# A change to a kernel

A Trainium2 kernel in raw Bass. Each change is traced through the code before it is run; then its result is given, and at the end why.

## The inputs

From the reference program:

~~~python
D_MODEL = 1024
BATCH = 1
SEQ = 512
DEPTH = 2
N_META = 16
N_EVEN = (DEPTH + 1) // 2
N_ODD = DEPTH // 2
S5_WIDTH = D_MODEL // 2
S5_GROUP = 16
S5_GROUPS = S5_WIDTH // S5_GROUP
S5_STATE = 64
S5_DT_MIN = 0.001
S5_DT_MAX = 0.1
SB_HEAD_DIM = 64
SB_WIDTH = D_MODEL // 2
SB_HEADS = SB_WIDTH // SB_HEAD_DIM
SB_BLOCK = 128
HG_WIDTH = D_MODEL
HG_DK = 128
HG_HEADS = HG_WIDTH // HG_DK
HG_DV = HG_WIDTH // HG_HEADS
HG_CHUNK = 64
D_FF = 4 * D_MODEL
IN_AB = S5_WIDTH + 3 * SB_WIDTH
IN_C = 4 * HG_WIDTH
ALPHA = (2.0 * DEPTH) ** 0.25
BETA = (8.0 * DEPTH) ** -0.25
LN_EPS = 1e-5
RMS_EPS = 1e-6
kernel_name = 'hybrid_s5_stickbreak_hgrn2_deepnorm_meta'
~~~

The reference program's inputs, by name, type and shape:

~~~text
x: float32 [1, 512, 1024]
meta: float32 [16, 1024]
w_in_ab: float32 [1, 1024, 2048]
s5_lam_re: float32 [1, 32, 64]
s5_lam_im: float32 [1, 32, 64]
s5_log_dt: float32 [1, 32]
s5_b_re: float32 [1, 32, 64, 16]
s5_b_im: float32 [1, 32, 64, 16]
s5_c_re: float32 [1, 32, 16, 64]
s5_c_im: float32 [1, 32, 16, 64]
s5_d: float32 [1, 32, 16]
s5_w_glu: float32 [1, 512, 512]
s5_b_glu: float32 [1, 512]
w_out_ab: float32 [1, 1024, 1024]
w_in_c: float32 [1, 1024, 4096]
hgrn_gamma: float32 [2, 1024]
hgrn_norm_g: float32 [1, 1024]
w_out_c: float32 [1, 1024, 1024]
ln_mix_g: float32 [2, 1024]
ln_mix_b: float32 [2, 1024]
mlp_w_up: float32 [2, 1024, 4096]
mlp_b_up: float32 [2, 4096]
mlp_w_down: float32 [2, 4096, 1024]
mlp_b_down: float32 [2, 1024]
ln_mlp_g: float32 [2, 1024]
ln_mlp_b: float32 [2, 1024]
~~~

## The kernel

This version passes the check below. Parts that the changes do not touch are left out, as marked.

~~~python
from contextlib import ExitStack
import concourse.bass as bass
from concourse import mybir
ALU = mybir.AluOpType
ACT = mybir.ActivationFunctionType
F32 = mybir.dt.float32
F32R = mybir.dt.float32r
I32 = mybir.dt.int32
P = 128
D = 1024
KC = D // P
SEQ, NMETA = 512, 16
L = SEQ + NMETA
LH = L // 2
LPAD = 640
LEAD = 112
# ... lines 17 to 22 left out
NBLK = 5
NPAIR = 4
# ... lines 25 to 34 left out
    for name, slots, tiles in [
        ("uqk", 6, 12), ("v", 2, 2 * NBLK), ("glu", 1, 4), ("out_ab", 4, 8),
        ("up00", 8, 16), ("down00", 8, 8), ("up01", 8, 16), ("down01", 8, 8),
        *layer1, ("g", 4, 8), ("out_c", 4, 8),
        ("up10", 8, 16), ("down10", 8, 8), ("up11", 8, 16), ("down11", 8, 8),
    ]:
# ... lines 41 to 52 left out
    for name, (_, _, _, tiles) in STAGES.items():
# ... lines 54 to 56 left out
            table.append((by, count[by]))
    return table
# ... lines 59 to 64 stand in the diff
    def step(self, ins):
        ins.then_inc(self.sem, 1)
        self.count += 1
    def settle(self):
        self.eng.wait_ge(self.sem, self.count)
def trunk(nc, x, meta, w_in_ab, s5_lam_re, s5_lam_im, s5_log_dt, s5_b_re, s5_b_im, s5_c_re, s5_c_im,
          s5_d, s5_w_glu, s5_b_glu, w_out_ab, w_in_c, hgrn_gamma, hgrn_norm_g, w_out_c,
          ln_mix_g, ln_mix_b, mlp_w_up, mlp_b_up, mlp_w_down, mlp_b_down, ln_mlp_g, ln_mlp_b, out):
    with ExitStack() as ctx:
        def sb(name, shape, dt=F32, where=ctx):
            return where.enter_context(nc.sbuf_tensor(name, shape, dt))
        def sem(name):
            return ctx.enter_context(nc.semaphore(name))
# ... lines 78 to 86 left out
        hh = sb("hh", [P, KC, LEAD + L], F32R)[:, :, LEAD:]
        hl = sb("hl", [P, KC, LEAD + L], F32R)[:, :, LEAD:]
# ... lines 89 to 96 left out
        ident = sb("ident", [P, P])
# ... lines 98 to 103 left out
        uqk = sb("uqk", [P, 12, L], F32, m0)
        v0 = sb("v0", [P, NBLK, 512], F32, m0)
# ... lines 106 to 120 left out
        meta_tok = sb("meta_tok", [NMETA, D], F32, m0x)
# ... lines 122 to 124 left out
        vq = sb("vq", [P, 4, 4, NCH], F32, m0a)
        m0a.close()
# ... lines 127 to 140 stand in the diff
        def carve(src, at, shape):
            n = 1
# ... lines 143 to 146 left out
        ga, ge = tmq[:, 0, :], tmq[:, 1, :]
# ... lines 148 to 158 left out
        on = kd
# ... lines 160 to 167 left out
        same = sb("same", [P, P], F32, m1)
# ... lines 169 to 176 left out
        m2.close()
        m3 = ExitStack()
# ... lines 179 to 191 stand in the diff
            b = 2 * ((STAGES[name][2] + t) % 2)
            return pb[:, b, :] if name in TOK else pb[:, b:b + 2, 0:LH]
        def halves(ap):
            return ap.rearrange("p (a c) -> p a c", a=2)
        def cols(name, ap):
            return ap[:, NMETA:L] if name in TOK else halves(ap)
# ... lines 198 to 211 left out
        consts = sem("consts")
        att_consts = sem("att_consts")
# ... lines 214 to 220 left out
        mix_ready = sem("mix_ready")
# ... lines 222 to 256 left out
        s5_y = sem("s5_y")
        ge_in = sem("ge_in")
        ge_gate = sem("ge_gate")
        ge_step = sem("ge_step")
# ... lines 261 to 275 stand in the diff
        hmask = sem("hmask")
        f_ln = sem("f_ln")
# ... lines 278 to 392 left out
        def _(pool):
            def low(c):
                if c < NSLOTS:
                    pool.wait_ge(w_hi, c + 1)
                    pool.tensor_tensor(wl[:, c % RING, :], raw[:, c % RING, :],
                                       wh[:, c % RING, :].bitcast(F32), ALU.subtract).then_inc(w_lo, 1)
# ... lines 399 to 402 left out
            def lows_ln(n):
# ... lines 404 to 420 left out
                if n < 3:
                    for m in range(KC):
                        pool.wait_ge(ln_out, 8 * n + m + 1)
                        pool.wait_ge(ln_hi, 8 * n + m + 1)
                        pool.tensor_tensor(flat(name, hl[:, m, :]), flat(name, h[:, m, :]),
                                           flat(name, hh[:, m, :].bitcast(F32)), ALU.subtract).then_inc(ready, 1)
            pool.memset(ident[:, :], 0.0).then_inc(consts, 1)
            pool.wait_ge(consts, 1)
# ... lines 429 to 448 stand in the diff
                pool.wait_ge(bt_turned, q)
# ... lines 450 to 454 left out
                decays(pool, q)
# ... lines 456 to 472 stand in the diff
                pool.wait_ge(ge_step, i * 5 + 1)
                pool.tensor_scalar(ga[:, :], ga[:, :], 0.044715, 1.0, ALU.mult, ALU.add).then_inc(ge_step, 1)
                pool.wait_ge(ge_step, i * 5 + 2)
                pool.tensor_tensor(ga[:, :], ga[:, :], y, ALU.mult).then_inc(ge_step, 1)
                pool.wait_ge(ge_step, i * 5 + 3)
                pool.tensor_scalar(ga[:, :], ga[:, :], -GATE_MAX / 1.5957691216057308, None, ALU.max).then_inc(ge_in, 1)
                pool.wait_ge(ge_gate, i + 1)
                pool.tensor_tensor(y, y, ge[:, :], ALU.mult).then_inc(ge_step, 1)
                pool.wait_ge(ge_step, i * 5 + 4)
                pool.tensor_copy(hh[:, i, :], y).then_inc(ge_step, 1)
                pool.wait_ge(ge_step, i * 5 + 5)
                pool.tensor_tensor(hl[:, i, :], y, hh[:, i, :].bitcast(F32), ALU.subtract).then_inc(y_ready, 1)
# ... lines 485 to 490 left out
            pool.affine_select(out=same[:, :], in_=same[:, :], compare_op=ALU.is_ge, fill=0.0,
                               base=0, pattern=[[1, P]], channel_multiplier=-1).then_inc(consts, 1)
# ... lines 493 to 495 left out
            def out_low(i):
                pool.wait_ge(mix_hi, 4 + i + 1)
                pool.tensor_tensor(ml[:, i, 16:L], (bc, lf)[i % 2][:, 16:L], mh[:, i, 16:L].bitcast(F32),
                                   ALU.subtract).then_inc(mix_ready, 1)
# ... lines 500 to 507 left out
                lows(name)
# ... lines 509 to 515 stand in the diff
                lh, ll = wh[:, c % RING, w0:w0 + P], wl[:, c % RING, w0:w0 + P]
# ... lines 517 to 525 left out
            def run(name, rh, rl, ready_=None, order=None, cols_=256, kcs=KC, first=0, between=None):
                s0, slots, t0, tiles = STAGES[name]
                per = tiles // slots
                for j in range(first, slots):
                    arrived(s0 + j)
                    for k in range(per):
                        t = j * per + k
                        if t0 + t >= 2:
                            pe.wait_ge(*free_bank(name, t))
                        for n, kc in enumerate(order or range(kcs)):
                            if j == 0 and k == 0 and ready_:
                                pe.wait_ge(*ready_(n))
                            mm = products(name, t, s0 + j, kc * cols_ + k * P, rh[:, kc, :], rl[:, kc, :], n == 0, n == kcs - 1)
                            if between and n < kcs - 1:
                                between(t, n)
                        mm.then_inc(tile_done, 1)
                        if between:
                            between(t, kcs - 1)
# ... lines 544 to 561 left out
            def run_tok(name, starts, pieces=None):
                s0, slots, t0, _ = STAGES[name]
                per = len(starts)
                for j in range(slots):
                    c = s0 + j
                    arrived(c)
                    for k, (a, rows) in enumerate(starts):
                        pe.wait_ge(*free_bank(name, j * per + k))
                        o = pb[0:rows, 2 * ((t0 + j * per + k) % 2), 0:256]
                        for kc in range(KC):
                            w = slice(kc * 256, (kc + 1) * 256)
                            pe.matmul(o, hh[:, kc, a:a + rows], wh[:, c % RING, w], start=kc == 0, stop=False)
                            pe.matmul(o, hh[:, kc, a:a + rows], wl[:, c % RING, w], start=False, stop=False)
                            mm = pe.matmul(o, hl[:, kc, a:a + rows], wh[:, c % RING, w], start=False, stop=kc == KC - 1)
                        mm.then_inc(tile_done, 1)
                        if pieces:
                            pieces(k)
# ... lines 579 to 610 left out
            pe.wait_ge(consts, 3)
            pe.wait_ge(x_in, 32)
            for kc in range(KC):
# ... lines 614 to 619 left out
                for t in range(4):
                    o = pb[:, b, NMETA + t * P:NMETA + (t + 1) * P] if t < 3 else pb[:, b + 1, 0:P]
                    mm = pe.transpose(o, x_tok[:, t, kc * P:(kc + 1) * P], ident[:, :])
                mm.then_inc(xt_done, 1)
            pe.wait_ge(rows_in, 16 * NROWS)
            pe.wait_ge(rows_set, 2)
# ... lines 626 to 632 stand in the diff
                for q in range(4):
# ... lines 634 to 640 stand in the diff
                if q:
                    pe.wait_ge(kt_copied, q)
                for ri in range(2):
                    for p in range(4):
                        mm = pe.transpose(pb[:, 4 + ri, p * P:(p + 1) * P],
                                          bt[:, ri, p].rearrange("p a b -> p (a b)"), ident[:, :])
                mm.then_inc(bt_turned, 1)
            def outputs(q):
                pe.wait_ge(ss_ready, q + 1)
                pe.wait_ge(kt_copied, q + 1)
                if 0 < q < 3:
                    pe.wait_ge(s5_y, q + FREE)
                for p in range(4):
                    o = pb[:, y_bank(q) + p // 2, (p % 2) * NCH:(p % 2 + 1) * NCH]
                    pe.matmul(o, kt[:, q % 2, p].rearrange("p a b -> p (a b)"), uj[q % 3][:, p, :],
                              start=p % 2 == 0, stop=False, skip_group_check=True)
                    for ri in range(2):
                        mm = pe.matmul(o, cm[:, q % 2, ri, p, 1:5].rearrange("p a b -> p (a b)"),
                                       ss[:, q % 2, ri, p, 0:NCH],
                                       start=False, stop=(p % 2 == 1 and ri == 1), skip_group_check=True)
                mm.then_inc(y_done, 1)
            turn_b(0)
            for q in range(4):
# ... lines 664 to 673 left out
                for p in range(4):
                    for ri in range(2):
                        mm = pe.matmul(pb[:, 4, p * P:(p + 1) * P], b0r[:, ri, p].rearrange("p a b -> p (a b)"),
                                       cm[:, q % 2, ri, p, 0:CH].rearrange("p a b -> p (a b)"),
                                       start=(p == 0 and ri == 0), stop=(p == 3 and ri == 1), skip_group_check=True)
                mm.then_inc(kern_done, 1)
                if q:
                    outputs(q - 1)
# ... lines 682 to 761 stand in the diff
            layer_norm(1)
# ... lines 763 to 777 left out
            def chunk_sums(i):
                vc = slice(i * P, (i + 1) * P)
                pe.wait_ge(kdt_ready, i * 2 + 2)
                pe.wait_ge(*emptied(f"i{i // 2}", NBLK - 1))
# ... lines 782 to 803 left out
            def pair(p):
                a, b = 2 * p - 2, 2 * p - 1
                def in_f(t, n):
                    if p and n == KC - 1:
                        chunk_sums(a) if t == 0 else head_output(a)
                def in_q(t, n):
                    if p and t == 0 and n == 3:
                        mean_squares(a)
                    if p and n == KC - 1:
                        keys(b) if t == 0 else chunk_sums(b)
                def in_i(k):
                    if p and k == 1:
                        head_output(b)
                    if p and k == 3:
                        mean_squares(b)
                if p == 0:
# ... lines 820 to 826 stand in the diff
                run_tok(f"i{p}", [(0, NMETA)] + [(NMETA + t * P, P) for t in range(4)], in_i)
# ... lines 828 to 845 left out
            for kc in range(KC):
                pe.wait_ge(mix_ready, 4 + kc + 1)
# ... lines 848 to 868 left out
        def _(act):
# ... lines 870 to 872 left out
            def high(c):
                if c < NSLOTS:
                    act.wait_ge(w_in[c % RING], 16 * (c // RING + 1))
                    act.activation(wh[:, c % RING, :], raw[:, c % RING, :], ACT.Copy).then_inc(w_hi, 1)
            def run(name, empty):
                s0, slots, t0, tiles = STAGES[name]
                per = tiles // slots
                for t in range(tiles):
                    act.wait_ge(tile_done, t0 + t + 1)
                    empty(t, dense(name, t), (t0 + t) % 2).then_inc(emptied_by["act"], 1)
                    if (t + 1) % per == 0:
                        high(s0 + t // per + 2)
# ... lines 885 to 895 left out
                (72, 80, hgrn_norm_g.rearrange("l (k c) -> (l k) c", c=P)),
# ... lines 897 to 903 stand in the diff
                if kc == 3:
# ... lines 905 to 907 left out
            act.activation(pt[:, 0, :], cols_b[:, 96:112], ACT.Exp).then_inc(par_act, 1)
            act.wait_ge(par_dve, 2)
            act.activation(pt[:, 3, :], pt[:, 1, :], ACT.Exp).then_inc(par_act, 1)
            act.activation(lbp[:, 3, :], lbp[:, 1, :], ACT.Exp).then_inc(par_act, 1)
            act.activation(lbp[:, 4, :], lbp[:, 2, :], ACT.Exp).then_inc(par_act, 1)
            act.wait_ge(par_dve, 3)
            act.activation(pt[:, 6, :], pt[:, 5, :], ACT.Sin).then_inc(par_act, 1)
            act.activation(pt[:, 7, :], pt[:, 5, :], ACT.Sin, scale=0.5).then_inc(par_act, 1)
# ... lines 916 to 918 left out
            def to_tok(dst, rows=lambda k: P):
                def empty(t, o, par):
                    j, k = divmod(t, NBLK)
                    n = rows(k)
                    return act.activation(dst[0:n, k, j * 256:(j + 1) * 256], pb[0:n, 2 * par, 0:256], ACT.Copy)
                return empty
            run("uqk", to_uqk)
            def u_rows(q):
                for p in range(4):
                    ut = uqk[32 * p:32 * p + 32, q, :].rearrange("p (c j) -> p c j", j=CH)
                    for k in range(CH):
                        ins = act.activation(uj[q % 3][32 * k:32 * k + 32, p, :], ut[:, :, CH - 1 - k], ACT.Copy)
                ins.then_inc(uj_ready, 1)
# ... lines 932 to 939 stand in the diff
                if q:
                    act.wait_ge(added, q)
                for ri in range(2):
                    ins = act.activation(btt[:, ri].rearrange("p a b -> p (a b)"), pb[:, 4 + ri, :], ACT.Copy)
# ... lines 944 to 947 left out
                for k in range(CH):
                    ins = act.activation(
                        kt[32 * k:32 * k + 32, q % 2, :, CH - 1 - k:CH, :],
                        pb[32 * k:32 * k + 32, 4, :].rearrange("p (a t c) -> p a t c", a=4, t=CH)[:, :, 0:k + 1, :],
                        ACT.Copy)
                ins.then_inc(kt_copied, 1)
                if q < 2:
# ... lines 955 to 1001 stand in the diff
                    act.wait_ge(tmp_free, first + t + 1)
                    if bias is None:
                        return act.activation(cols(name, tmp[:, par, :]), o, func)
                    return act.activation(cols(name, tmp[:, par, :]), o, func, bias=bias(t))
                return empty
            s0, _, t0, per = STAGES["glu"]
            for m in range(per):
# ... lines 1009 to 1014 left out
                act.activation(e, e, ACT.Exp, scale=-1.0).then_inc(gate_ready, 1)
            high(s0 + 2)
            for m in range(4):
                act.wait_ge(glu_out, m + 1)
                act.activation(hh[:, m, :], uqk[:, m, :], ACT.Copy).then_inc(mix_hi, 1)
            def guess_inv_sqrt(x_, o, ready_, n):
# ... lines 1021 to 1023 left out
                act.activation(o, o, ACT.Exp, scale=-0.5).then_inc(guessed, 1)
            def run_ln(n, bias=None):
# ... lines 1026 to 1049 left out
                for m in range(KC):
# ... lines 1051 to 1053 left out
                    if n < 3:
                        act.activation(flat(name, hh[:, m, :]), hm, ACT.Identity, bias=b).then_inc(ln_hi, 1)
                    act.activation(hm, hm, ACT.Identity, bias=b).then_inc(ln_out, 1)
            run_ln(0)
            def mlp(layer):
                for half in range(2):
                    c0 = 64 + 32 * layer + 16 * half
# ... lines 1061 to 1065 left out
            def f_gate(n):
# ... lines 1067 to 1074 left out
                act.activation(lf[:, :], e, ACT.Ln, bias=lbp[:, 5, n:n + 1],
                               scale=lbp[:, 6, n:n + 1]).then_inc(f_ln, 1)
            def f_decay(n):
                act.wait_ge(f_b, n + 1)
                act.activation(qd[:, n, :], bc[:, :], ACT.Exp).then_inc(f_exp, 1)
                act.activation(tmq[:, n % 2, :], bc[:, :], ACT.Exp, scale=-1.0).then_inc(f_exp, 1)
            def take_k(i):
                act.wait_ge(k_turned, i + 1)
                act.activation(kdt[0:16, 0, :], pb[0:16, 6, 0:P], ACT.Copy).then_inc(kdt_ready, 1)
# ... lines 1084 to 1162 left out
        def _(dve):
            me = Chain(dve, dve_self)
            TT, TS, STT = dve.tensor_tensor, dve.tensor_scalar, dve.scalar_tensor_tensor
# ... lines 1166 to 1190 left out
            def step(ins):
                me.step(ins)
                me.settle()
# ... lines 1194 to 1267 left out
            def powers_times(o, k1, srcr, srci, neg, done):
# ... lines 1269 to 1276 left out
                if neg:
                    line1 = o[:, 1].rearrange("p a b c -> p (a b c)")
                    STT(line1, line1, -1.0, t.rearrange("p a b c -> p (a b c)"), ALU.mult, ALU.subtract).then_inc(done, 1)
# ... lines 1280 to 1325 left out
            def outputs(q):
                dve.wait_ge(y_done, q + 1)
                for p in range(4):
                    ps = slice(32 * p, 32 * p + 32)
                    ut = uqk[ps, q, :].rearrange("p (c j) -> p c j", j=CH)
                    for t in range(CH):
                        ins = STT(ut[:, :, t], ut[:, :, t], cols_b[ps, 52 + q:53 + q],
                                  pb[32 * t:32 * t + 32, y_bank(q) + p // 2, (p % 2) * NCH:(p % 2 + 1) * NCH],
                                  ALU.mult, ALU.add)
                ins.then_inc(s5_y, 1)
            xr, xi = pb[:, 0:2, 0:LH], pb[:, 2:4, 0:LH]
            va, vb, vc, vd = (vq[:, k] for k in range(4))
            for q in range(4):
# ... lines 1339 to 1355 left out
                step(TT(sr, va, vc, ALU.subtract))
                me.step(TT(va, eq, vd, ALU.mult))
                step(TT(vc, fq, vb, ALU.mult))
                TT(si, va, vc, ALU.add).then_inc(ss_ready, 1)
                dve.wait_ge(ss_ready, q + 1)
# ... lines 1361 to 1414 stand in the diff
                    dve.wait_ge(tile_done, t0 + m + 1)
                    TS(halves(tmp[:, (t0 + m) % 2, :]), dense("glu", m), cols_b[:, 48 + m:49 + m], -GATE_MAX,
                       ALU.add, ALU.max).then_inc(emptied_by["dve"], 1)
                if m >= 1:
                    n = m - 1
                    dve.wait_ge(gate_ready, n + 1)
                    TT(uqk[:, n, :], uqk[:, n, :], tmp[:, (t0 + n) % 2, :], ALU.mult).then_inc(glu_out, 1)
                    dve.wait_ge(glu_out, n + 1)
                    dve.sem_inc(tmp_free, 1)
            for m in range(4):
                dve.wait_ge(mix_hi, m + 1)
                TT(hl[:, m, :], uqk[:, m, :], hh[:, m, :].bitcast(F32), ALU.subtract).then_inc(mix_ready, 1)
            def residual(name):
                _, _, t0, tiles = STAGES[name]
                for t in range(tiles):
                    hm = flat(name, h[:, t, :])
                    wait_tile(name, t)
                    STT(hm, hm, ALPHA, flat(name, tmp[:, (t0 + t) % 2, :]), ALU.mult, ALU.add).then_inc(tmp_free, 1)
# ... lines 1433 to 1437 left out
            def layer_norm(n, scale, bias=None):
# ... lines 1439 to 1444 left out
                for t in range(4):
                    wait_tile(name, t)
                    STT(hm(t), hm(t), scale, flat(name, tmp[:, (t0 + t) % 2, :]), ALU.mult, ALU.add).then_inc(tmp_free, 1)
# ... lines 1448 to 1455 left out
                for m in range(4):
                    TT(cols(name, h[:, m, :]), cols(name, h[:, m, :]), ln_bank(name, 4), ALU.subtract).then_inc(centred, 1)
                for m in range(4, KC):
                    STT(cols(name, h[:, m, :]), cols(name, h[:, m, :]), scale, ln_bank(name, 4), ALU.mult,
                        ALU.subtract).then_inc(centred, 1)
# ... lines 1461 to 1466 left out
                for t in range(4, KC - 1):
# ... lines 1468 to 1470 left out
                    dve.sem_inc(tmp_free, 1)
# ... lines 1472 to 1479 left out
                dve.sem_inc(emptied_by["dve"], 1)
                dve.sem_inc(tmp_free, 1)
# ... lines 1482 to 1485 left out
                STT(cols(name, total[:, :]), ln_bank(name, 4), LN_EPS, cols(name, sqs[:, :]), ALU.add,
                    ALU.subtract).then_inc(var_out, 1)
# ... lines 1488 to 1496 left out
            def hidden(name):
                t0 = STAGES[name][2]
                freed = 2 + tmp_before(name)
                for t in range(16):
# ... lines 1501 to 1507 left out
                    TT(flat(name, hidl[:, t, :]), a, flat(name, hidh[:, t, :].bitcast(F32)), ALU.subtract).then_inc(hid_ready, 1)
# ... lines 1509 to 1543 left out
            mask = same[:, :].bitcast(I32)
            def mask_scores(i):
# ... lines 1546 to 1549 left out
                dve.tensor_copy(d0[:, :, :], elz[:, i:i + 1, :].broadcast_to([P, P, 8])).then_inc(d_ready, 1)
# ... lines 1551 to 1571 left out
            def gate(n):
# ... lines 1573 to 1577 left out
                if n >= 2:
                    dve.wait_ge(mix_ready, 4 + n - 1)
                STT((bc, lf)[n % 2][:, 16:L], on[:, n, 16:L], cols_b[:, 72 + n:73 + n], e, ALU.mult, ALU.mult).then_inc(ho, 1)
# ... lines 1581 to 1587 stand in the diff
                if p:
# ... lines 1589 to 1645 left out
~~~

## The check

Each version is built for the chip and then run in the instruction-level simulator with its race detector on. The run must end, and the outputs must be finite and agree with the reference within bounds. A version can fail by a data race, a semaphore race, a deadlock, NaN or inf, wrong values, a read of memory that it has not written, or a refusal by the build. The simulator fills memory that was never written with NaN and refuses most reads of bytes that still belong to an earlier tile.

## Change 1, to the kernel above

~~~diff
--- before.py
+++ after.py
@@ -59,6 +59,10 @@
 EMPTIED = _emptied()
 FREE = 1
 NROWS = 13
+BIG = 1.0e30
+UNIT_A = 432
+UNIT = (UNIT_A, 400, 512)
+NUNIT = 6 * NPAIR
 class Chain:
     def __init__(self, eng, sem):
         self.eng, self.sem, self.count = eng, sem, 0
@@ -127,14 +131,18 @@
         m0b = ExitStack()
         ntri = sb("ntri", [P, P], F32, m0b)
         nones = sb("nones", [P, P], F32, m0b)
-        vis = sb("vis", [P, P], F32, m0b)
-        qs = sb("qs", [P, L], F32, m0b)
-        ks = sb("ks", [P, LPAD], F32, m0b)
-        vs = sb("vs", [P, NBLK, P], F32, m0b)
+        hide = sb("hide", [P, UNIT_A], F32, m0b)
+        hide0 = sb("hide0", [P, 8 * NMETA], F32, m0b)
+        ident_r = sb("ident_r", [P, P], F32R, m0b)
+        hide_r = sb("hide_r", [P, UNIT_A], F32R, m0b)
+        hide0_r = sb("hide0_r", [P, 8 * NMETA], F32R, m0b)
         al = sb("al", [P, 2, 512], F32, m0b)
-        sp = sb("sp", [P, 2, 512], F32, m0b)
-        later = sb("later", [P, 2, 512], F32, m0b)
-        w_att = sb("w_att", [P, 2, 512], F32, m0b)
+        sp = sb("sp", [P, 6, 512], F32, m0b)
+        sp0 = sb("sp0", [P, 8 * NMETA], F32, m0b)
+        w0 = sb("w0", [P, 8 * NMETA], F32, m0b)
+        lb = sb("lb", [P, 2, 144], F32, m0b)
+        lc = sb("lc", [P, 2, 272], F32, m0b)
+        w_att = sb("w_att", [P, 3, 512], F32, m0b)
         m0b.close()
         m0.close()
         sqs = sb("sqs", [P, L])
@@ -179,13 +187,6 @@
         o_tok = sb("o_tok", [P, 4, D], F32, m3)
         m3.close()
         pb = ctx.enter_context(nc.psum_tensor("pb", [P, 8, 512], F32))
-        UQ = [512] + [max(P * (4 - u), 16) for u in range(1, 5)]
-        UW = [32] + [L - UQ[u] for u in range(1, 5)]
-        def own_block(w, u):
-            if u == 0:
-                return (w[:, 0:32].rearrange("p (a b) -> p a b", a=2),
-                        vis[:, 0:16].unsqueeze(1).broadcast_to([P, 2, 16]))
-            return (w[:, 0:112], vis[:, 16:P]) if u == 4 else (w[:, 0:P], vis[:, :])
         def spans(name):
             return [(0, NMETA, L)] if name in TOK else [(0, 0, LH), (1, LH, L)]
         def dense(name, t):
@@ -261,15 +262,19 @@
         y_ready = sem("y_ready")
         gate_ready = sem("gate_ready")
         glu_out = sem("glu_out")
-        ks_staged = sem("ks_staged")
-        vs_staged = sem("vs_staged")
+        z0_ready = sem("z0_ready")
+        l0_ready = sem("l0_ready")
+        sp0_ready = sem("sp0_ready")
+        acc0_ready = sem("acc0_ready")
+        w0_ready = sem("w0_ready")
+        pv0_done = sem("pv0_done")
+        mask_r = sem("mask_r")
         z_ready = sem("z_ready")
         l_ready = sem("l_ready")
         sp_ready = sem("sp_ready")
         later_ready = sem("later_ready")
         acc_ready = sem("acc_ready")
         w_ready = sem("w_ready")
-        wm_ready = sem("wm_ready")
         pv_done = sem("pv_done")
         o_hi = sem("o_hi")
         o_evac = sem("o_evac")
@@ -429,20 +434,11 @@
             pool.affine_select(out=ident[:, :], in_=ident[:, :], compare_op=ALU.not_equal, fill=1.0,
                                base=0, pattern=[[-1, P]], channel_multiplier=1).then_inc(consts, 1)
             pool.memset(mean_w[:, :], 1.0 / D).then_inc(consts, 1)
-            pool.memset(v0[:, NBLK - 1, :], 0.0).then_inc(consts, 1)
             pool.memset(half_w[:, :], 2.0 / D).then_inc(consts, 1)
             low(0)
             low(1)
             lows("uqk")
             lows("v")
-            def stage_pair(i):
-                if i:
-                    pool.wait_ge(z_ready, i * 10)
-                pool.tensor_copy(qs[:, :], uqk[:, i + 4, :]).then_inc(ks_staged, 1)
-                pool.tensor_copy(ks[:, 0:L], uqk[:, i + 8, :]).then_inc(ks_staged, 1)
-                if i:
-                    pool.wait_ge(pv_done, i * 10 + FREE)
-                pool.tensor_copy(vs[:, :, :], v0[:, :, i * P:(i + 1) * P]).then_inc(vs_staged, 1)
             pool.wait_ge(wb_ready, 1)
             pool.wait_ge(wc_ready, 1)
             for q in range(1, 4):
@@ -456,17 +452,23 @@
                 c_blocks(pool, q).then_inc(cm_ready, 1)
             pool.memset(ntri[:, :], -1.0).then_inc(att_consts, 1)
             pool.memset(nones[:, :], -1.0).then_inc(att_consts, 1)
-            pool.memset(vis[:, :], 1.0).then_inc(att_consts, 1)
-            pool.memset(ks[:, L:LPAD], 0.0).then_inc(att_consts, 1)
+            pool.memset(hide[:, :], 0.0).then_inc(att_consts, 1)
+            pool.memset(hide0[:, :], 0.0).then_inc(att_consts, 1)
             pool.wait_ge(att_consts, 4)
             pool.affine_select(out=ntri[:, :], in_=ntri[:, :], compare_op=ALU.is_ge, fill=0.0,
                                base=0, pattern=[[-1, P]], channel_multiplier=1).then_inc(att_consts, 1)
-            pool.affine_select(out=vis[:, :], in_=vis[:, :], compare_op=ALU.is_gt, fill=0.0,
-                               base=0, pattern=[[1, P]], channel_multiplier=-1).then_inc(att_consts, 1)
-            stage_pair(0)
+            for c0 in (16, 160):
+                pool.affine_select(out=hide[:, c0:c0 + P], in_=hide[:, c0:c0 + P], compare_op=ALU.is_gt, fill=-BIG,
+                                   base=0, pattern=[[1, P]], channel_multiplier=-1).then_inc(att_consts, 1)
+            hide0_v = hide0[:, :].rearrange("p (a b) -> p a b", a=8)
+            pool.affine_select(out=hide0_v, in_=hide0_v, compare_op=ALU.is_gt, fill=-BIG,
+                               base=0, pattern=[[0, 8], [1, NMETA]], channel_multiplier=-1).then_inc(att_consts, 1)
+            pool.affine_select(out=hide[:, 0:16], in_=hide[:, 0:16], compare_op=ALU.is_gt, fill=-BIG,
+                               base=P - NMETA, pattern=[[1, NMETA]], channel_multiplier=-1).then_inc(att_consts, 1)
+            pool.wait_ge(att_consts, 9)
+            pool.affine_select(out=hide[:, 0:16], in_=hide[:, 0:16], compare_op=ALU.is_ge, fill=-BIG,
+                               base=NMETA - P, pattern=[[0, NMETA]], channel_multiplier=1).then_inc(att_consts, 1)
             for i in range(NPAIR):
-                if i:
-                    stage_pair(i)
                 y = uqk[:, i, :]
                 pool.wait_ge(s5_y, 4 + FREE)
                 pool.tensor_tensor(ga[:, :], y, y, ALU.mult).then_inc(ge_step, 1)
@@ -509,7 +511,6 @@
             lows_ln(3)
         @block.tensor
         def _(pe):
-            pe.sem_inc(pv_done, FREE)
             def arrived(c):
                 pe.wait_ge(w_lo, c + 1)
             def products(name, t, c, w0, rh, rl, first, last, hi=True, lo=True):
@@ -626,7 +627,6 @@
             pe.transpose(pb[:, 4, 0:P], lin_a[:, :], ident[:, :])
             pe.transpose(pb[:, 5, 0:112], lin_b[:, :], ident[0:112, 0:112]).then_inc(rows_t, 1)
             pe.wait_ge(xt_res, 16)
-            pe.wait_ge(consts, 4)
             run("uqk", hh, hl, lambda n: (ready, n + 1))
             pe.wait_ge(bc_in, 16 * 6)
             for ri in range(2):
@@ -634,7 +634,7 @@
                     mm = pe.transpose(pb[:, 6 + ri, q * P:(q + 1) * P], cn[:, ri, q].rearrange("p d c -> p (d c)"),
                                       ident[:, :])
             mm.then_inc(c_turned, 1)
-            run_tok("v", [(b * P, min(P, L - b * P)) for b in range(NBLK)])
+            run_tok("v", [(min(b * P, L - P), P) for b in range(NBLK)])
             pe.wait_ge(*emptied("v", 9))
             def turn_b(q):
                 pe.wait_ge(bt_ready, q + 1)
@@ -682,80 +682,115 @@
                 if q < 3:
                     turn_b(q + 1)
             outputs(3)
-            pe.wait_ge(att_consts, 6)
+            pe.wait_ge(att_consts, 10)
+            pe.wait_ge(mask_r, 3)
             pe.wait_ge(rotated, 4)
             pe.wait_ge(kt_copied, 4)
-            def unit(n):
-                return divmod(n, 5)
-            def z(i, n):
-                hd, u = unit(n)
-                ps = slice(64 * hd, 64 * hd + 64)
-                if n == 4:
+            def head(g):
+                i, n = divmod(g, 6)
+                s, hd = divmod(n, 2)
+                return i, n, s, hd, slice(64 * hd, 64 * hd + 64)
+            def z0():
+                pe.wait_ge(s5_y, 3 + FREE)
+                for hd8 in range(8):
+                    i, hd = divmod(hd8, 2)
+                    ps = slice(64 * hd, 64 * hd + 64)
+                    pe.matmul(pb[:, 6, NMETA * hd8:NMETA * (hd8 + 1)], uqk[ps, i + 8, 0:P], uqk[ps, i + 4, 0:NMETA],
+                              start=hd8 == 0, stop=False, skip_group_check=True)
+                pe.matmul(pb[:, 6, 0:8 * NMETA], ident_r[:, :], hide0_r[:, :], start=False, stop=False,
+                          skip_group_check=True).then_inc(z0_ready, 1)
+            def acc0():
+                pe.wait_ge(sp0_ready, 1)
+                pe.matmul(pb[:, 6, 0:8 * NMETA], ntri[:, :], sp0[:, :], start=False, stop=True,
+                          skip_group_check=True).then_inc(acc0_ready, 1)
+            def pv0():
+                pe.wait_ge(w0_ready, 1)
+                for hd8 in range(8):
+                    i, hd = divmod(hd8, 2)
+                    mm = pe.matmul(pb[64 * hd:64 * hd + 64, 7, NMETA * i:NMETA * (i + 1)], v0[:, 0, 64 * hd8:64 * hd8 + 64],
+                                   w0[:, NMETA * hd8:NMETA * (hd8 + 1)], start=i == 0, stop=i == 3, skip_group_check=True)
+                mm.then_inc(pv0_done, 1)
+            def z(g):
+                i, n, s, hd, ps = head(g)
+                k, q = uqk[ps, i + 8, :], uqk[ps, i + 4, :]
+                if g == 4:
                     pe.wait_ge(s5_y, 4 + FREE)
-                if n >= 5:
-                    pe.wait_ge(w_ready, i * 10 + (n - 4))
-                b = 4 - u
-                if u == 0:
-                    pe.matmul(pb[:, 0, 0:16], ks[ps, 4 * P:5 * P], qs[ps, 512:L], start=True, stop=False,
-                              skip_group_check=True)
-                    mm = pe.matmul(pb[:, 0, 16:32], ks[ps, 0:P], qs[ps, 0:16], start=False, stop=True,
-                                   skip_group_check=True)
+                if g >= 6:
+                    pe.wait_ge(w_ready, g - 5)
+                def part(c0, c1, k0, q0, start=False):
+                    pe.matmul(pb[:, n, c0:c1], k[:, k0:k0 + P], q[:, q0:L], start=start, stop=False, skip_group_check=True)
+                if s == 0:
+                    part(0, 16, L - P, 512, True)
+                    part(16, 160, 384, 384)
+                    part(160, 432, 256, 256)
+                    c, mask = 288, hide_r[:, 0:288]
+                elif s == 1:
+                    part(0, 400, 128, 128, True)
+                    c, mask = P, hide_r[:, 16:144]
                 else:
-                    mm = pe.matmul(pb[:, u, 0:UW[u]], ks[ps, b * P:(b + 1) * P], qs[ps, UQ[u]:L],
-                                   start=True, stop=True)
-                mm.then_inc(z_ready, 1)
-            def acc(i, n):
-                hd, u = unit(n)
-                pe.wait_ge(sp_ready, i * 10 + (n + 1))
-                pe.wait_ge(l_ready, i * 10 + (n + 1))
-                if u:
-                    pe.wait_ge(later_ready, i * 8 + (4 * hd + u))
-                mm = pe.matmul(pb[:, u, 0:UW[u]], ntri[:, :], sp[:, n % 2, 0:UW[u]], start=False, stop=u == 0,
-                               skip_group_check=True)
-                if u:
-                    a = UQ[u - 1] - 16
-                    mm = pe.matmul(pb[:, u, UQ[u - 1] - UQ[u]:UW[u]], nones[:, :], later[:, (n - 1) % 2, a:512],
-                                   start=False, stop=True, skip_group_check=True)
+                    part(0, 512, 0, NMETA, True)
+                    c, mask = P - NMETA, hide_r[:, 32:144]
+                pe.matmul(pb[:, n, 0:c], ident_r[:, :], mask, start=False, stop=False,
+                          skip_group_check=True).then_inc(z_ready, 1)
+            def acc(g):
+                i, n, s, hd, ps = head(g)
+                sa, sb_ = sp[:, hd, :], sp[:, 2 + hd, :]
+                pe.wait_ge(sp_ready, g + 1)
+                def later(c0, c1, x_, stop):
+                    return pe.matmul(pb[:, n, c0:c1], nones[:, :], x_, start=False, stop=stop, skip_group_check=True)
+                pe.matmul(pb[:, n, 0:UNIT[s]], ntri[:, :], sp[:, n, 0:UNIT[s]], start=False, stop=False, skip_group_check=True)
+                if s == 0:
+                    later(144, 160, sa[:, 0:16], False)
+                    later(416, 432, sa[:, 0:16], False)
+                    mm = later(288, 432, sa[:, 16:160], True)
+                elif s == 1:
+                    later(128, 256, sa[:, 160:288], False)
+                    pe.wait_ge(later_ready, 4 * i + hd + 1)
+                    mm = later(256, 400, lb[:, hd, :], True)
+                else:
+                    later(112, 240, sb_[:, 0:P], False)
+                    pe.wait_ge(later_ready, 4 * i + hd + 3)
+                    mm = later(240, 512, lc[:, hd, :], True)
                 mm.then_inc(acc_ready, 1)
-            def pv(i, n):
-                hd, u = unit(n)
-                pe.wait_ge(wm_ready, i * 10 + (n + 1))
-                if n == 0:
-                    pe.wait_ge(vs_staged, i + 1)
-                    pe.wait_ge(s5_y, 4 + FREE)
-                if u == 0:
-                    pe.wait_ge(o_evac, i * 4 + 2 * hd + FREE)
-                    pe.matmul(pb[64 * hd:64 * hd + 64, 7, 0:16], vs[:, 0, 64 * hd:64 * hd + 64],
-                              w_att[:, n % 2, 16:32], start=True, stop=True, skip_group_check=True)
-                b, c = 4 - u, 16 if u == 0 else UW[u]
-                mm = pe.matmul(pb[64 * hd:64 * hd + 64, 5 + hd, UQ[u] - 16:512], vs[:, b, 64 * hd:64 * hd + 64],
-                               w_att[:, n % 2, 0:c], start=u == 0, stop=u == 4, skip_group_check=True)
+            def pv(g):
+                i, n, s, hd, ps = head(g)
+                h8 = 2 * i + hd
+                pe.wait_ge(w_ready, g + 1)
+                if n == 0 and i == 0:
+                    pe.wait_ge(w0_ready, 1)
+                elif n == 0:
+                    pe.wait_ge(o_evac, i)
+                def part(c0, b, x_, start=False, stop=False):
+                    return pe.matmul(pb[ps, 6 + i % 2, c0:512], v0[:, b, 64 * h8:64 * h8 + 64], x_, start=start, stop=stop,
+                                     skip_group_check=True)
+                w = w_att[:, g % 3, :]
+                if s == 0:
+                    part(496, 4, w[:, 0:16], True)
+                    part(368, 3, w[:, 16:160])
+                    mm = part(240, 2, w[:, 160:432])
+                elif s == 1:
+                    mm = part(112, 1, w[:, 0:400])
+                else:
+                    mm = part(0, 0, w[:, 0:512], stop=True)
                 mm.then_inc(pv_done, 1)
-            def pair(i, last):
-                for n in range(10):
-                    acc(i, n)
-                    if n >= 2:
-                        pv(i, n - 2)
-                    if n < 7:
-                        z(i, n + 3)
-                    if n >= 8 and not last:
-                        next_z(i, n - 8)
-                if not last:
-                    next_z(i, 2)
-                pv(i, 8)
-                pv(i, 9)
-            def next_z(i, n):
-                pe.wait_ge(ks_staged, i * 2 + 4)
-                pe.wait_ge(w_ready, i * 10 + (6 + n))
-                z(i + 1, n)
-            pe.wait_ge(ks_staged, 2)
-            z(0, 0)
-            z(0, 1)
-            z(0, 2)
-            for i in range(NPAIR):
-                pair(i, i == NPAIR - 1)
+            z0()
+            z(0)
+            z(1)
+            acc0()
+            for g in range(NUNIT):
+                acc(g)
+                if g == 1:
+                    pv0()
+                if g >= 2:
+                    pv(g - 2)
+                if g % 2 == 0:
+                    for k in (g + 2, g + 3):
+                        if k < NUNIT:
+                            z(k)
+            pv(NUNIT - 2)
+            pv(NUNIT - 1)
             run("glu", hh, hl, lambda n: (y_ready, n + 1), cols_=512, kcs=4)
-            run("out_ab", hh, hl, lambda n: (o_evac, 16 + FREE) if n < 4 else (mix_ready, n - 3),
+            run("out_ab", hh, hl, lambda n: (o_evac, n + 2) if n < 4 else (mix_ready, n - 3),
                 order=[4, 5, 6, 7, 0, 1, 2, 3], between=ln_parts(0, KC))
             layer_norm(0)
             mlp(0, 0)
@@ -820,7 +855,7 @@
                     run_after("f0", 1)
                 else:
                     if p == 1:
-                        pe.wait_ge(consts, 6)
+                        pe.wait_ge(consts, 5)
                     keys(a)
                     run(f"f{p}", hh, hl, between=in_f)
                 run(f"q{p}", hh, hl, between=in_q)
@@ -897,7 +932,6 @@
             ]:
                 act.dma_start(lin_b[r0:r1, :], src).then_inc(rows_in, 16)
             act.dma_start(ldt[96:112, :], s5_log_dt[0].rearrange("(a s) -> a s", s=2)).then_inc(rows_in, 16)
-            act.sem_inc(o_evac, FREE)
             for kc in range(KC):
                 act.wait_ge(xt_res, 2 * (kc + 1))
                 act.activation(hh[:, kc, :], h[:, kc, :], ACT.Copy).then_inc(xt_hi, 1)
@@ -932,8 +966,7 @@
             act.wait_ge(*emptied("uqk", 11))
             u_rows(0)
             u_rows(1)
-            act.wait_ge(consts, 4)
-            run("v", to_tok(v0, lambda k: P if k < NBLK - 1 else NMETA))
+            run("v", to_tok(v0))
             act.wait_ge(zeroed, 1)
             for q in range(4):
                 act.wait_ge(bt_turned, q + 1)
@@ -955,47 +988,61 @@
                     if q == 1:
                         act.wait_ge(y_done, 1)
                     u_rows(q + 2)
-            for i in range(NPAIR):
-                def pre(n):
-                    hd, u = divmod(n, 5)
-                    c = UW[u]
-                    a = al[:, n % 2, 0:c]
-                    act.wait_ge(z_ready, i * 10 + (n + 1))
-                    if n >= 2:
-                        act.wait_ge(sp_ready, i * 10 + (n - 1))
-                    me.step(act.activation(a, pb[:, u, 0:c], ACT.Abs))
-                    me.settle()
-                    me.step(act.activation(a, a, ACT.Exp, scale=-1.0))
-                    me.settle()
-                    act.activation(a, a, ACT.Ln, bias=1.0).then_inc(l_ready, 1)
-                def weigh(n):
-                    hd, u = divmod(n, 5)
-                    c = UW[u]
-                    act.wait_ge(acc_ready, i * 10 + (n + 1))
-                    if n >= 2:
-                        act.wait_ge(pv_done, i * 10 + (n - 1 + FREE))
-                    act.activation(w_att[:, n % 2, 0:c], pb[:, u, 0:c], ACT.Exp).then_inc(w_ready, 1)
-                def outputs(hd):
-                    ps = slice(64 * hd, 64 * hd + 64)
-                    act.wait_ge(pv_done, i * 10 + (5 * hd + 5) + FREE)
-                    act.activation(hh[ps, i + 4, 16:L], pb[ps, 5 + hd, :], ACT.Copy).then_inc(o_hi, 1)
-                    act.activation(hh[ps, i + 4, 0:16], pb[ps, 7, 0:16], ACT.Copy).then_inc(o_hi, 1)
-                for n in range(10):
-                    pre(n)
-                    if n >= 2:
-                        weigh(n - 2)
-                    if n == 7:
-                        outputs(0)
-                    if n == 4:
-                        act.wait_ge(ge_in, i + 1)
-                        me.step(act.activation(ge[:, :], ga[:, :], ACT.Exp, scale=-2.0 * 0.7978845608028654))
-                        me.settle()
-                        me.step(act.activation(ge[:, :], ge[:, :], ACT.Ln, bias=1.0))
-                        me.settle()
-                        act.activation(ge[:, :], ge[:, :], ACT.Exp, scale=-1.0).then_inc(ge_gate, 1)
-                weigh(8)
-                weigh(9)
-                outputs(1)
+            act.wait_ge(att_consts, 10)
+            act.activation(ident_r[:, :], ident[:, :], ACT.Copy).then_inc(mask_r, 1)
+            act.activation(hide_r[:, :], hide[:, :], ACT.Copy).then_inc(mask_r, 1)
+            act.activation(hide0_r[:, :], hide0[:, :], ACT.Copy).then_inc(mask_r, 1)
+            def softplus_part(a, x_):
+                me.step(act.activation(a, x_, ACT.Abs))
+                me.settle()
+                me.step(act.activation(a, a, ACT.Exp, scale=-1.0))
+                me.settle()
+                return act.activation(a, a, ACT.Ln, bias=1.0)
+            def pre(g):
+                n = g % 6
+                c = UNIT[n // 2]
+                act.wait_ge(z_ready, g + 1)
+                if g >= 2:
+                    act.wait_ge(sp_ready, g - 1)
+                softplus_part(al[:, g % 2, 0:c], pb[:, n, 0:c]).then_inc(l_ready, 1)
+            def weigh(g):
+                n = g % 6
+                c = UNIT[n // 2]
+                act.wait_ge(acc_ready, g + 1)
+                if g >= 3:
+                    act.wait_ge(pv_done, g - 2)
+                act.activation(w_att[:, g % 3, 0:c], pb[:, n, 0:c], ACT.Exp).then_inc(w_ready, 1)
+            def outputs(i):
+                act.wait_ge(pv_done, 6 * i + 6)
+                act.activation(hh[:, i + 4, 16:L], pb[:, 6 + i % 2, :], ACT.Copy).then_inc(o_hi, 1)
+            def gelu_gate(i):
+                act.wait_ge(ge_in, i + 1)
+                me.step(act.activation(ge[:, :], ga[:, :], ACT.Exp, scale=-2.0 * 0.7978845608028654))
+                me.settle()
+                me.step(act.activation(ge[:, :], ge[:, :], ACT.Ln, bias=1.0))
+                me.settle()
+                act.activation(ge[:, :], ge[:, :], ACT.Exp, scale=-1.0).then_inc(ge_gate, 1)
+            act.wait_ge(z0_ready, 1)
+            softplus_part(w0[:, :], pb[:, 6, 0:8 * NMETA]).then_inc(l0_ready, 1)
+            for g in range(NUNIT):
+                i, n = divmod(g, 6)
+                pre(g)
+                if g == 1:
+                    act.wait_ge(acc0_ready, 1)
+                    act.activation(w0[:, :], pb[:, 6, 0:8 * NMETA], ACT.Exp).then_inc(w0_ready, 1)
+                if g >= 2:
+                    weigh(g - 2)
+                if g == 3:
+                    act.wait_ge(pv0_done, 1)
+                    act.activation(hh[:, 4:8, 0:NMETA], pb[:, 7, 0:4 * NMETA].rearrange("p (a b) -> p a b", a=4),
+                                   ACT.Copy).then_inc(o_hi, 1)
+                if i and n == 2:
+                    outputs(i - 1)
+                if n == 4:
+                    gelu_gate(i)
+            weigh(NUNIT - 2)
+            weigh(NUNIT - 1)
+            outputs(NPAIR - 1)
             def into_tmp(name, func, bias=None):
                 first = tmp_before(name)
                 def empty(t, o, par):
@@ -1361,54 +1408,46 @@
                 if q:
                     outputs(q - 1)
             outputs(3)
-            dve.wait_ge(att_consts, 6)
-            for i in range(NPAIR):
-                def soft(n):
-                    hd, u = divmod(n, 5)
-                    c = UW[u]
-                    o = sp[:, n % 2, 0:c]
-                    dve.wait_ge(l_ready, i * 10 + (n + 1))
-                    if n >= 2:
-                        dve.wait_ge(acc_ready, i * 10 + (n - 1))
-                    me.step(STT(o, pb[:, u, 0:c], 0.0, al[:, n % 2, 0:c], ALU.max, ALU.add))
-                    me.settle()
-                    d, m = own_block(o, u)
-                    TT(d, d, m, ALU.mult).then_inc(sp_ready, 1)
-                def hide(n):
-                    hd, u = divmod(n, 5)
-                    w, m = own_block(w_att[:, n % 2, :], u)
-                    dve.wait_ge(w_ready, i * 10 + (n + 1))
-                    STT(w, w, 1.0, m, ALU.min, ALU.mult).then_inc(wm_ready, 1)
-                def sum_later(n):
-                    hd, u = divmod(n, 5)
-                    if n >= 1:
-                        dve.wait_ge(acc_ready, i * 10 + n)
-                    o, a = later[:, n % 2, :], UQ[u] - 16
-                    dve.wait_ge(sp_ready, i * 10 + (n + 1))
-                    if u == 0:
-                        dve.tensor_copy(o[:, a:512], sp[:, n % 2, 0:16]).then_inc(later_ready, 1)
-                    else:
-                        c = UQ[u - 1] - UQ[u]
-                        me.step(dve.tensor_copy(o[:, a:a + c], sp[:, n % 2, 0:c]))
-                        dve.wait_ge(later_ready, i * 8 + (4 * hd + u))
-                        TT(o[:, a + c:512], sp[:, n % 2, c:UW[u]], later[:, (n - 1) % 2, a + c:512],
-                           ALU.add).then_inc(later_ready, 1)
-                def outputs_low(hd):
-                    ps = slice(64 * hd, 64 * hd + 64)
-                    dve.wait_ge(o_hi, i * 4 + 2 * hd + 2)
-                    for c0, c1, o in [(16, L, pb[ps, 5 + hd, :]), (0, 16, pb[ps, 7, 0:16])]:
-                        TT(hl[ps, i + 4, c0:c1], o, hh[ps, i + 4, c0:c1].bitcast(F32), ALU.subtract).then_inc(o_evac, 1)
-                for n in range(10):
-                    soft(n)
-                    if n % 5 < 4:
-                        sum_later(n)
-                    if n >= 2:
-                        hide(n - 2)
-                    if n == 7:
-                        outputs_low(0)
-                hide(8)
-                hide(9)
-                outputs_low(1)
+            def soft(g):
+                n = g % 6
+                c = UNIT[n // 2]
+                dve.wait_ge(l_ready, g + 1)
+                if g >= 6:
+                    dve.wait_ge(acc_ready, g - 3)
+                STT(sp[:, n, 0:c], pb[:, n, 0:c], 0.0, al[:, g % 2, 0:c], ALU.max, ALU.add).then_inc(sp_ready, 1)
+            def later_a(g, hd):
+                a, o = sp[:, hd, :], lb[:, hd, :]
+                dve.wait_ge(sp_ready, g + 1)
+                me.step(TT(o, a[:, 288:432], a[:, 16:160], ALU.add))
+                me.settle()
+                TT(o[:, P:144], o[:, P:144], a[:, 0:16], ALU.add).then_inc(later_ready, 1)
+            def later_b(g, i, hd):
+                a, b, o = sp[:, hd, :], sp[:, 2 + hd, :], lc[:, hd, :]
+                dve.wait_ge(sp_ready, g + 1)
+                dve.wait_ge(later_ready, 4 * i + hd + 1)
+                me.step(TT(o[:, 0:P], b[:, P:256], a[:, 160:288], ALU.add))
+                TT(o[:, P:272], b[:, 256:400], lb[:, hd, :], ALU.add).then_inc(later_ready, 1)
+            def outputs_low(i):
+                dve.wait_ge(o_hi, i + 2)
+                TT(hl[:, i + 4, 16:L], pb[:, 6 + i % 2, :], hh[:, i + 4, 16:L].bitcast(F32),
+                   ALU.subtract).then_inc(o_evac, 1)
+            dve.wait_ge(l0_ready, 1)
+            STT(sp0[:, :], pb[:, 6, 0:8 * NMETA], 0.0, w0[:, :], ALU.max, ALU.add).then_inc(sp0_ready, 1)
+            for g in range(NUNIT):
+                i, n = divmod(g, 6)
+                s, hd = divmod(n, 2)
+                soft(g)
+                if s == 0:
+                    later_a(g, hd)
+                if s == 1:
+                    later_b(g, i, hd)
+                if g == 4:
+                    dve.wait_ge(o_hi, 1)
+                    TT(hl[:, 4:8, 0:NMETA], pb[:, 7, 0:4 * NMETA].rearrange("p (a b) -> p a b", a=4),
+                       hh[:, 4:8, 0:NMETA].bitcast(F32), ALU.subtract).then_inc(o_evac, 1)
+                if i and n == 3:
+                    outputs_low(i - 1)
+            outputs_low(NPAIR - 1)
             t0 = STAGES["glu"][2]
             for m in range(5):
                 if m < 4:
@@ -1581,7 +1620,7 @@
             for p in range(NPAIR):
                 a, b = 2 * p - 2, 2 * p - 1
                 if p == 1:
-                    dve.wait_ge(consts, 6)
+                    dve.wait_ge(consts, 5)
                 if p:
                     mask_scores(a)
                 clamp(2 * p)
~~~

### Trace

1. Hunks in order.
- Constants UNIT=(432,400,512), NUNIT=24.
- `m0b` loses vis/qs/ks/vs/later. It gains hide, hide0, three F32R copies, four more `sp` slots (six in all), sp0/w0/lb/lc and a third `w_att` slot.
- Own-block helpers go; semaphores are swapped.
- Pool: the v0 memset and staging go, additive masks come in, `att_consts` ends at 10.
- PE: FREE seed and `consts` wait go, v block 4 starts at 400, attention is rewritten on banks 0-5 with 6/7 for outputs, and `out_ab` waits change.
- `consts` 6 becomes 5.
- ACT and DVE attention are rewritten.

2. `consts`. The printed increments are ident memset 1, ident select 2, mean_w 3, half_w 4, and the `same` select 5. The former last count was 6 with the v0 memset, so 5 fits. PE's early wait of 3 still covers ident. Waits on left-out lines cannot be checked.

3. v block 4. `min(b*P, L-P)` gives 400 with 128 rows, so `hh[:, kc, 400:528]` stays inside L. `to_tok(v0)` writes all 128 rows, so the removed memset leaves no unwritten row. PE waits `emptied("v", 9)` before attention. ACT empties v after uqk on a FIFO queue, so both buffers are written before PE reads them directly.

4. Masks. Four memsets reach 4; ntri 5; two triangles 7; hide0 8; the first select on columns 0:16 gives 9; after `wait_ge(att_consts, 9)` the second gives 10. For columns 0:16 the key is 400+r and the query 512+c. The first select keeps 112+c>r, the second r>=112, so only keys 512 and up that precede the query survive. The duplicate keys 400..511 are hidden. Columns 144:160 and 288:432 stay 0. ACT waits for 10 and PE for `mask_r` 3.

5. z shapes. s=0: 0:16 (queries 512..), 16:160 (384..527), 160:432 (256..527), mask 0:288. s=1: 400 columns from query 128, mask 16:144. s=2: 512 columns from query 16 against keys 0..127; keep when 16+c>r, which is `hide_r[:, 32:144]`, 112 wide. All fit one 512-column bank. Only the first part has start, and later parts find cleared bits and overwrite.

6. Can -1e30 yield NaN? Zero entries of ident_r times -1e30 are 0. Abs gives 1e30, Exp with scale -1 gives 0, Ln(0+1) gives 0, max(z,0)+0 gives 0. The final Exp gives 0. All values stay finite, and a hidden key adds nothing to the later sums.

7. acc sums. Block 3's queries 512+ are columns 144:160 and get sa[0:16]. Block 2 has 288:432 for queries 384+ and 416:432 for 512+. Block 1 takes sa[160:288] at 128:256 and lb (144 wide) at 256:400. Block 0 takes sb_[0:128] at 112:240 and lc (272 wide) at 240:512. lb is a[288:432]+a[16:160], with a[0:16] added at 128:144. lc is b[128:256]+a[160:288], then b[256:400]+lb. Every later key is counted once.

8. `later_ready` per pair: a0 makes 4i+1, a1 4i+2, b0 4i+3, b1 4i+4. acc at n=2+hd waits 4i+hd+1 and at n=4+hd waits 4i+hd+3. The first TT of later_b is not settled before the second raises the semaphore; the Trainium skill's TensorE page gives VectorE a strict FIFO queue, and the two TTs write disjoint halves. lb's dependent add does have a settle.

9. Slot reuse. soft(6) overwrites sp[0], which acc(0) and acc(2) read; `acc_ready` >= 3 covers both. soft(8) needs 5, covering acc(4), which reads sp[2] and lc[0]. later_a(6) rewrites lb[0] after acc(2). weigh(3) reuses w_att slot 0 after `pv_done` >= 1. pre(2) reuses al slot 0 after `sp_ready` >= 1. z(6) waits `w_ready` >= 1, and z(23) waits 18, meaning units 0..17 are weighed.

10. Output banks. z0 waits s5_y 3+FREE and z(4) waits 4+FREE. `outputs(q)` waits only for 0<q<3, consistent with q=3 living in banks 4/5, but y_bank itself is left out. pv(0) enters bank 6 after w0_ready, past ACT's last read. pv(6) enters bank 7 after o_evac 1, the meta subtract. pv(12) waits 2 (low(0), bank 6) and pv(18) waits 3 (low(1), bank 7). out_ab with n=0 waits 2 and with n=3 waits 5, exactly all increments. Later columns of pv share one start per head, and the two heads sit in different quadrants.

11. Deadlock? PE order is z0, z(0), z(1), acc0, acc(0), z(2), z(3), acc(1), pv0, acc(2), pv(0), z(4), z(5). ACT runs w0 softplus, pre(0), pre(1), w0 Exp, pre(2), weigh(0), each with its z issued. Middle: ACT at g=8 waits pv_done 6, i.e. pv(5) in PE trip 7, which needs weigh(5) of ACT trip 7. DVE low(0) at g=9 follows. pv(6) in PE trip 8 needs o_evac 1 from g=4. Last: pv(22) and pv(23) need weigh(22) and weigh(23), which need acc(22) and acc(23), already issued. ACT's gelu_gate depends on pool, which now only waits on s5_y, ge_step and ge_gate. No cycle.

12. Do the new bytes collide with S5 data? Offsets within m0b: hide ends at 2752, hide0 3264, hide0_r 6016, al 10112, sp 22400, w0 23424, lb 24576, lc 26752, w_att 32896. The old total was 25152. Pool's new writes end at 3264; it used to write qs/ks/vs there and beyond at the same program point. ACT's mask copies lie in 3264:6016, inside that old range, after att_consts 10. The rest is written after z0, which follows PE's outputs(3) and so ss_ready 4. Whether the extra 7744 bytes meet `tmq` (ga, ge) in the overlaid arena rests on left-out allocations and cannot be formed.

13. z0 alternates K=64 slices at partitions 0 and 64, i.e. row tiles 0 and 64, all writing bank 6 in all quadrants with no wait between them. The Trainium skill's PSUM page says different row tiles may not access one bank at the same time, and that on silicon this raises an error or gives wrong sums. Columns are disjoint and the instructions share one in-order queue, so a detector of unordered accesses between instructions has an order for them; one that models row-tile collisions would object. pv0 uses column tiles with K=128, which is allowed.

14. Meta path: w0 is read by DVE (sp0), PE's acc0 then reads sp0, and w0 is rewritten by ACT after acc0_ready. pv0 takes `v0[:, 0, 64*hd8:...]` into partitions 64*hd, columns 16*i, which matches the copy into hh[:, 4:8, 0:16].

15. Weighing: arithmetic, counts and slot reuse all close. Riskiest is z0's row-tile sharing of bank 6, ordered only by PE's queue; next is the arena growth. Neither is a certain fault from the printed lines, and sp reuse is closed by `dve.wait_ge(acc_ready, g - 3)`. The forecast is a pass, with a bank conflict as the main alternative.

Verdict before the run: it passes the check (chance of passing: 70 in 100).

### Result

The version failed with a data race.

~~~text
PsumBankConflict: PSUM bank conflict (core 0): PE WRITE(pb) and the earlier PE WRITE(pb) both use PSUM bank 6, partitions 0-31, and nothing orders them: the earlier instruction is PE instruction #1011 and engine PE is only synchronized with PE instructions through #998. PSUM collision: two Tensor Engine matmuls from different row tiles (stationary operands at SBUF partitions 0 and 64, tiling mode 64x128) write the same PSUM bank quadrant (partitions 0-127 and 0-127) without ordering. The PE array runs different row tiles of one tiling mode concurrently; on trn2 this is NRT error 1004 (PSUM_COLLISION) at 4 or more fp32 columns per matmul and silently wrong sums at 1-2 columns.
Prior Instruction I-1842 :  PE Matmult wait:S[s5_y]>=4 out=[dt.float32@pb_set+3072:[[4096, 128], [1, 16]]] in=[dt.float32@uqk_set+2112:[[6336, 64], [1, 16]], dt.float32@uqk_set+4224:[[6336, 64], [1, 128]]] start_tensor_calc=True stop_tensor_calc=False tile_size=(64, 128) tile_position=(0, 0) 
Current Instruction I-1843 :  PE Matmult out=[dt.float32@pb_set+3088:[[4096, 128], [1, 16]]] in=[dt.float32@uqk_set+407616:[[6336, 64], [1, 16]], dt.float32@uqk_set+409728:[[6336, 64], [1, 128]]] start_tensor_calc=False stop_tensor_calc=False tile_size=(64, 128) tile_position=(64, 0) 
~~~

## Trying a fix

Step 13 found this fault. PE instruction I-1842 is z0's head 0, from partition 0 into bytes 3072 of `pb_set`; I-1843 is head 1, from partition 64 into 3088. Both write bank 6 with only queue order, so one completion wait must separate the row tiles.

~~~diff
--- before.py
+++ after.py
@@ -693,9 +693,13 @@
             def z0():
                 pe.wait_ge(s5_y, 3 + FREE)
-                for hd8 in range(8):
-                    i, hd = divmod(hd8, 2)
+                for hd in range(2):
                     ps = slice(64 * hd, 64 * hd + 64)
-                    pe.matmul(pb[:, 6, NMETA * hd8:NMETA * (hd8 + 1)], uqk[ps, i + 8, 0:P], uqk[ps, i + 4, 0:NMETA],
-                              start=hd8 == 0, stop=False, skip_group_check=True)
+                    for i in range(4):
+                        hd8 = 2 * i + hd
+                        mm = pe.matmul(pb[:, 6, NMETA * hd8:NMETA * (hd8 + 1)], uqk[ps, i + 8, 0:P],
+                                       uqk[ps, i + 4, 0:NMETA], start=hd8 == 0, stop=False, skip_group_check=True)
+                    if hd == 0:
+                        mm.then_inc(z0_ready, 1)
+                        pe.wait_ge(z0_ready, 1)
                 pe.matmul(pb[:, 6, 0:8 * NMETA], ident_r[:, :], hide0_r[:, :], start=False, stop=False,
                           skip_group_check=True).then_inc(z0_ready, 1)
@@ -1023,5 +1027,5 @@
                 me.settle()
                 act.activation(ge[:, :], ge[:, :], ACT.Exp, scale=-1.0).then_inc(ge_gate, 1)
-            act.wait_ge(z0_ready, 1)
+            act.wait_ge(z0_ready, 2)
             softplus_part(w0[:, :], pb[:, 6, 0:8 * NMETA]).then_inc(l0_ready, 1)
             for g in range(NUNIT):
~~~

The four matmuls from partition 0 complete before any from partition 64 starts. `z0_ready` reaches 1 there and 2 after the mask, and ACT now waits for 2. Each head keeps its columns, and the only start is still issued first. Every z(g) uses one row tile per bank. The remaining risks are the larger attention arena, whose neighbours are partly left out, and a later fault that this early stop hid. Chance of passing: 77 in 100.

The patched version passed the check.

The run confirms that a completion wait between the head groups clears the conflict, with the enlarged arena kept; it was not run on a chip. It cures the fault and gives up only the overlap of the heads' products in `z0`. "into bytes 3072" is false: 3072 is 6 × 512 fp32 elements. "must separate" is too strong, since separate banks also serve. "Every z(g) uses one row tile per bank" omits the full-height `ident_r` mask product.

## Why change 1 failed

TensorE writes from different row tiles of one tiling mode may not go to one PSUM bank and quadrant unless software orders them; the message and the page cited in step 13 both say so. Before the change, the second head's `z` reused a bank only behind `pe.wait_ge(w_ready, i * 10 + (n - 4))`.

A chip would be harmed: 16 fp32 columns per matmul are in the range for which message and page give an error status. This kernel was not run on one.

The trace in hindsight. Step 13 found the exact pair and the right rule, and granted that a detector that models row-tile collisions would object, but weighed against it that "the instructions share one in-order queue, so a detector of unordered accesses between instructions has an order for them". That was assumed. The page it cites leaves the ordering to software, so queue order is no protection. Step 15 repeated the error with "Neither is a certain fault".

The printed diff gave the contrast to that wait in the removed `z`. The new `z` puts the heads in different banks, `n`. Only `z0` had neither protection.

Step 8 also rests on queue order, using VectorE's strict FIFO to cover the first, unsettled TT of `later_b` under `later_ready`. The removed `sum_later` had the same shape, and the patched version keeps the lines of `later_b`. The row-tile rule concerns TensorE only. The arena growth of step 12 was not the reported fault, and the patched version keeps all of it.

To carry over. When small-K matmuls of one tiling mode are packed into one PSUM bank, list each one's SBUF start partition: two row tiles (here 0 and 64) writing the same bank and quadrant need a wait or an explicit drain between them or separate banks, whatever their columns and despite the shared PE queue.
